# A change to a kernel

A Trainium2 kernel in Tile. Each change is traced through the code before it is run; then its result is given, and at the end why.

## The inputs

From the reference program:

~~~python
D_MODEL = 1024
BATCH = 1
SEQ = 512
DEPTH = 1
DEC_BATCH = 8
DEC_SEQ = 4
PAST_LEN = 512
PAGE_SIZE = 128
D_MIX = D_MODEL
H_ATT = 4
ATT_DQ = 64
ATT_KDIM = 2 * ATT_DQ
ATT_DV = D_MIX // 2 // H_ATT
H_ML = 4
ML_DH = D_MIX // 2 // H_ML
FFN_DIM = 2816
NUM_BUCKETS = 32
MAX_DISTANCE = 128
Q_BLOCK = 128
MLSTM_CHUNK = 64
EPS = 1e-6
D_IN = H_ATT * (2 * ATT_KDIM + ATT_DV) + 4 * H_ML * ML_DH + 2 * H_ML
kernel_name = 'hymba_diffattn_mlstm_macaron_step'
_drawn_inputs = setup_inputs
def setup_inputs(seed: int = 0) -> dict:
    key = jax.random.key(seed)
    ks = jax.random.split(key, 24)
    n_pages = PAST_LEN // PAGE_SIZE
    n_used = DEC_BATCH * n_pages
    n_phys = n_used + n_used // 4
    def nrm(k, shape, s):
        return jax.random.normal(k, shape, jnp.float32) * s
    x_prompt = nrm(ks[0], (BATCH, SEQ, D_MODEL), 1.0)
    x_sample = nrm(ks[1], (DEC_BATCH, DEC_SEQ, D_MODEL), 1.0)
    cache_k = nrm(ks[2], (DEPTH, n_phys, PAGE_SIZE, H_ATT, ATT_KDIM), 1.0)
    cache_v = nrm(ks[3], (DEPTH, n_phys, PAGE_SIZE, H_ATT, ATT_DV), 1.0)
    state_C = nrm(ks[4], (DEPTH, DEC_BATCH, H_ML, ML_DH, ML_DH), 0.1)
    state_n = nrm(ks[5], (DEPTH, DEC_BATCH, H_ML, ML_DH), 0.1)
    state_m = nrm(ks[6], (DEPTH, DEC_BATCH, H_ML), 1.0)
    page_table = jax.random.permutation(ks[7], n_phys)[:n_used].reshape(DEC_BATCH, n_pages).astype(jnp.int32)
    rel_bias = nrm(ks[8], (NUM_BUCKETS, H_ATT), 0.5)
    norm_gains = 1.0 + nrm(ks[9], (DEPTH, 6, D_MODEL), 0.05)
    ffn_w_gate = nrm(ks[10], (DEPTH, 2, D_MODEL, FFN_DIM), D_MODEL ** -0.5)
    ffn_w_up = nrm(ks[11], (DEPTH, 2, D_MODEL, FFN_DIM), D_MODEL ** -0.5)
    ffn_w_down = nrm(ks[12], (DEPTH, 2, FFN_DIM, D_MODEL), FFN_DIM ** -0.5)
    w_in = nrm(ks[13], (DEPTH, D_MODEL, D_IN), D_MODEL ** -0.5)
    b_i = nrm(ks[14], (DEPTH, 1, H_ML), 0.1)
    b_f = jnp.linspace(3.0, 6.0, H_ML, dtype=jnp.float32)[None, None, :] + nrm(ks[15], (DEPTH, 1, H_ML), 0.1)
    b_gates = jnp.concatenate([b_i, b_f], axis=1)
    lam_q = nrm(ks[16], (DEPTH, 2, ATT_DQ), 0.1)
    lam_k = nrm(ks[17], (DEPTH, 2, ATT_DQ), 0.1)
    attn_norm = 1.0 + nrm(ks[18], (DEPTH, ATT_DV), 0.05)
    mlstm_norm = 1.0 + nrm(ks[19], (DEPTH, ML_DH), 0.05)
    w_out = nrm(ks[20], (DEPTH, D_MIX, D_MODEL), D_MIX ** -0.5)
    return {'x_prompt': x_prompt, 'x_sample': x_sample, 'cache_k': cache_k, 'cache_v': cache_v,
            'state_C': state_C, 'state_n': state_n, 'state_m': state_m, 'page_table': page_table,
            'rel_bias': rel_bias, 'norm_gains': norm_gains, 'ffn_w_gate': ffn_w_gate, 'ffn_w_up': ffn_w_up,
            'ffn_w_down': ffn_w_down, 'w_in': w_in, 'b_gates': b_gates, 'lam_q': lam_q, 'lam_k': lam_k,
            'attn_norm': attn_norm, 'mlstm_norm': mlstm_norm, 'w_out': w_out}
def setup_inputs(seed=0):
    import zlib
    import numpy as np
    out = dict(_drawn_inputs(seed))
    spreads = {}
    factors = {'lam_q': 8.0, 'lam_k': 15.978, 'mlstm_norm': 2.971, 'attn_norm': 3.76}
    for name, (base, spread) in spreads.items():
        noise = np.random.default_rng([zlib.crc32(name.encode()), seed]).standard_normal(out[name].shape)
        drawn = base * np.exp(spread * noise) if base else spread * noise
        out[name] = __import__('jax').numpy.asarray(drawn.astype(out[name].dtype))
    for name, factor in factors.items():
        out[name] = (out[name] * factor).astype(out[name].dtype)
    return out
~~~

## The kernel

This version passes the check below. Parts that the changes do not touch are left out, as marked.

~~~python
import math
from contextlib import ExitStack
import numpy as np
import concourse.bass as bass
import concourse.tile as tile
from concourse import mybir
from concourse.bass import IndirectOffsetOnAxis
F32 = mybir.dt.float32
F32R = mybir.dt.float32r
I32 = mybir.dt.int32
AF = mybir.ActivationFunctionType
ALU = mybir.AluOpType
AX = mybir.AxisListType
PSUM = bass.MemoryType.PSUM
D = 1024
SEQ = 512
NB = 8
NT = 4
NS = NB * NT
T = SEQ + NS
HA = 288
HB = T - HA
BLOCKS = (((0, 128), (128, 128), (256, 32)), ((288, 128), (416, 128)))
PAST = 512
PAGE = 128
NPG = PAST // PAGE
H = 4
DH = 128
DQ = 64
FFN = 2816
KT = D // 128
KF = FFN // 128
LATE = 10
WK = 4
A_STEPS = 5
KEPT = 3
# ... lines 37 to 44 stand in the diff
NEG = -1.0e30
LAM0 = 0.8 - 0.6 * math.exp(-0.3 * 0)
def _bucket(n):
    n = np.maximum(n, 0)
    me = NBK // 2
    ratio = np.maximum(n, me).astype(np.float32) / np.float32(me)
    large = me + (np.log(ratio).astype(np.float32) / np.float32(math.log(MAXD / me))
                  * np.float32(NBK - me)).astype(np.int32)
    return np.where(n < me, n, np.minimum(large, NBK - 1))
class _Pack:
    def __init__(self):
        self.cols = {}
        self.parts = []
        self.w = 0
    def add(self, name, a):
        a = np.asarray(a, np.float32)
        self.cols[name] = (self.w, a.shape[0], a.shape[1])
        self.parts.append((self.w, a))
        self.w += a.shape[1]
    def array(self):
# ... lines 65 to 68 left out
def _constants():
    P = np.arange(128)
    base = _Pack()
    base.add("ident", np.eye(128))
# ... lines 73 to 108 left out
class _Side:
# ... lines 110 to 117 left out
    def add(self, name, gen):
        self.queues[name].append(gen)
    def step(self, *names):
        for name in names or self.queues:
            q, act = self.queues[name], self.active[name]
            while q and len(act) < self.width[name]:
                act.append(q.pop(0))
# ... lines 125 to 133 left out
def _take(gen, n):
    for _ in range(n):
# ... lines 136 to 139 left out
class _Builder:
    def __init__(self, tc, ins, outs, ctx):
# ... lines 142 to 146 left out
        self.cb, self.cm, self.cs = _constants()
    def cols(self, half):
        return slice(0, HA) if half == 0 else slice(HA, T)
    def hw(self, half):
        return HA if half == 0 else HB
    def load_raw(self, src, cols):
        nk = src.shape[1]
        t = self.raw.tile([128, 8, 256], F32, name="raw")
        self.nc.sync.dma_start(out=t[:, 0:nk, 0:cols], in_=src)
        return t
    def split(self, raw, nk, c0, pool=None):
        nc = self.nc
        w = []
        for k0 in range(0, nk, WK):
# ... lines 161 to 163 left out
            nc.scalar.copy(out=wh[:, 0:n], in_=s)
# ... lines 165 to 169 left out
    def mm3(self, ps, w, xh, xl, k0, first, last):
        nc = self.nc
        for k, (wh, wl) in enumerate(w):
            st = first and k == 0
            sp = last and k0 + k == last - 1
# ... lines 175 to 183 left out
    def smp_tile(self, half):
        return self.smp.tile([128, 512], F32, name="smp")[:, 0:self.hw(half)]
    def ps_tile(self):
        return self.aux.tile([128, 512], F32, name="aux")
    def table(self):
        self.tc.keep_in_program_order(self.nc.scalar.preload_act_table_set("natural_log_exp_and_others"))
    def rstd_act(self, src, dim, out):
        nc = self.nc
        n = out.shape[0]
        nc.scalar.activation(out=out, in_=src, func=AF.Ln, scale=1.0 / dim, bias=self.eps[0:n, 0:1])
        nc.scalar.activation(out=out, in_=out, func=AF.Exp, scale=-0.5)
    def rstd(self, ss, n, out):
        ps = self.ps_tile()
        self.nc.tensor.matmul(ps[:, 0:n], lhsT=self.ones, rhs=ss, start=True, stop=True)
        self.rstd_act(ps[:, 0:n], D, out)
    def h_tiles(self, half):
        n = self.hw(half)
        return [self.h8.tile([128, KT, HA], F32R, name="h8")[:, :, 0:n] for _ in range(2)]
# ... lines 202 to 229 left out
    def post_evac(self, ps, m, half, gi, first, hold=False):
# ... lines 231 to 267 left out
    def ffn_first(self, li, between=None):
        raws = [self.raw.tile([128, 8, 256], F32, name="raw") for _ in range(2)]
        for sub in range(2):
            cs = slice(sub * 128, sub * 128 + 128)
            for t, w in zip(raws, self.ffn_views(li)):
                self.nc.sync.dma_start(out=t[:, :, cs], in_=w[:, :, cs])
# ... lines 274 to 276 left out
    def ffn_weights(self, li, first=None, skip=0):
        wg, wu, _ = self.ffn_views(li)
        for mc in range(KF // 2):
            cs = slice(mc * 256, mc * 256 + 256)
            if mc == 0:
                rg, ru = first or self.ffn_first(li)
            else:
                rg, ru = self.load_raw(wg[:, :, cs], 256), self.load_raw(wu[:, :, cs], 256)
# ... lines 285 to 290 left out
    def u_tiles(self, li, ctx):
        up = ctx.enter_context(self.tc.tile_pool(name="u%d" % li, bufs=1))
        fp = ctx.enter_context(self.tc.tile_pool(name="ft%d" % li, bufs=2))
        return up.tile([128, KF, T], F32R, name="uh%d" % li), self.u_rows(up, li, 0, KF - LATE), fp
    def u_rows(self, pool, li, m0, m1):
        t = pool.tile([128, m1 - m0, T], F32R, name="ul%d_%d" % (li, m0))
        return [t[:, m, :] for m in range(m1 - m0)]
    def ffn(self, li, hs, ws, gpost, finish, before=None, u=None, lead=None, done=None):
# ... lines 299 to 301 left out
        def weight():
            return ready.pop(0) if ready else next(gen)
        with ExitStack() as ctx:
            uh, ul, fp = u or self.u_tiles(li, ctx)
            sgs = {}
            def gate_out(pg, m, half, early=False):
                n = self.hw(half)
                sg = fp.tile([128, HA], F32, name="sg", bufs=3)[:, 0:n]
                nc.vector.tensor_tensor(out=sg, in0=pg, in1=self.rs(hs, half), op=ALU.mult)
# ... lines 311 to 319 left out
            def upper_out(pu, m, half):
                sl = self.cols(half)
                sg = sgs.pop((m, half))
# ... lines 323 to 325 left out
                nc.scalar.copy(out=uh[:, m, sl], in_=uu)
                nc.vector.tensor_tensor(out=ul[m][:, sl], in0=uu, in1=uh[:, m, sl].bitcast(F32), op=ALU.subtract)
            def gate(m, half, w):
                pg = self.acc_tile(half)
                _run(self.mmh(pg, w, hs, half))
                gate_out(pg, m, half)
# ... lines 332 to 335 left out
            w = [weight() for _ in range(3)]
            pg, pu, pn = done or (self.acc_tile(0), self.smp_tile(0), self.smp_tile(0))
            if not lead:
                first = [self.mmh(p, x, hs, 0) for p, x in zip((pg, pu, pn), w)]
# ... lines 340 to 346 left out
            for k in range(KT):
                if k == (6 if lead else 1):
                    self.rs(hs, 0)
                    gate_out(pg, 0, 0, True)
# ... lines 351 to 372 left out
            self.post_tiles(self.h8, "h8")
            groups = [(k0, min(WK, KF - k0)) for k0 in range(0, KF, WK)]
            def tiles(m):
                cs = slice(m * 128, m * 128 + 128)
                ra = self.raw.tile([128, 16, 128], F32, name="raw")
                nc.sync.dma_start(out=ra, in_=wd[:, 0:16, cs])
                rb = self.raw.tile([128, 16, 128], F32, name="raw")
                nc.sync.dma_start(out=rb[:, 0:6, :], in_=wd[:, 16:22, cs])
# ... lines 381 to 403 left out
    def next_h(self, gi, weights, take):
        hs = [None, None]
        ws = (weights, [])
        def steps():
# ... lines 408 to 410 left out
            ws[1].append(next(weights))
            with self.tc.issue_after(self.last_evac):
                ws[1].extend(next(weights) for _ in range(take - 1))
# ... lines 414 to 419 left out
    def memory(self):
        nc, tc, ec = self.nc, self.tc, self.ctx.enter_context
        self.per = ec(tc.tile_pool(name="per", bufs=1))
        self.h8 = ec(tc.tile_pool(name="h8", bufs=4))
# ... lines 424 to 428 left out
        self.aux = ec(tc.tile_pool(name="auxp", bufs=3, space=PSUM))
        self.smp = ec(tc.tile_pool(name="smpp", bufs=2, space=PSUM))
        per = self.per
        self.X = per.tile([128, KT, T], F32, name="X")
        self.base = per.tile([128, self.cb.w], F32, name="base")
        self.ident = self.base[:, 0:128]
# ... lines 435 to 439 left out
    def setup(self):
# ... lines 441 to 452 left out
        for kk in range(2):
            cs = slice(kk * 512, kk * 512 + 512)
            for b, (t0, n) in enumerate(BLOCKS[0]):
                nc.sync.dma_start(out=xt[0:n, b, cs], in_=xp[t0:t0 + n, cs])
        def second():
            for b, (t0, n) in enumerate(BLOCKS[1]):
                n0 = min(t0 + n, SEQ) - t0
# ... lines 460 to 463 left out
        nc.tensor.transpose(gp[:, 0:48], gt, self.ident[0:48, 0:48])
# ... lines 465 to 470 left out
        def turn(half, k):
            c0 = half * HA
            ps = self.acc_tile(0) if half == 0 and k in (3, 4) else self.ps_tile()
            for b, (t0, n) in enumerate(BLOCKS[half]):
                nc.tensor.transpose(ps[:, t0 - c0:t0 - c0 + n], xt[0:n, 3 * half + b, k * 128:k * 128 + 128],
                                    self.ident[0:n, 0:n])
# ... lines 477 to 481 left out
        def copy(half, k, f):
            f(out=self.X[:, k, self.cols(half)], in_=xps.pop((half, k)))
# ... lines 484 to 486 left out
        ps = self.acc_tile(0), self.smp_tile(0), self.smp_tile(0)
# ... lines 488 to 492 left out
        jobs = {"t": turn, "h": parts, "w": split, "m": step, "s": sums,
                "a": lambda *a: copy(*a, nc.scalar.copy), "d": lambda *a: copy(*a, nc.vector.tensor_copy)}
# ... lines 495 to 503 left out
    def bias_windows(self, space):
        nc = self.nc
        o, r, w = self.cs.cols["oh"]
# ... lines 507 to 510 left out
        ps = self.ps_tile()
# ... lines 512 to 517 left out
    def mix_consts(self, mp, gk):
# ... lines 519 to 522 left out
        w = self.cs.cols["oh"][0]
# ... lines 524 to 531 left out
        pt = gk.tile([128, NB * NPG], I32, name="pt")
        pf = i["page_table"].rearrange("b n -> (b n)")
        nc.gpsimd.dma_start(out=pt, in_=bass.AP(tensor=pf.tensor, offset=pf.offset, ap=[[0, 128], [1, NB * NPG]]))
# ... lines 535 to 538 left out
        def scv(name):
            o, r, w = self.cs.cols[name]
# ... lines 541 to 558 left out
        ps = self.ps_tile()
# ... lines 560 to 566 left out
        ptf = gk.tile([128, NB * NPG], F32, name="ptf")
        nc.vector.tensor_copy(out=ptf, in_=pt)
        nc.vector.tensor_scalar(out=ptf, in0=ptf, scalar1=float(PAGE), scalar2=mcv("pcol"), op0=ALU.mult, op1=ALU.add)
        self.idx = mp.tile([128, NB * NPG], I32, name="idx")
# ... lines 571 to 578 left out
    def gate_weights(self):
# ... lines 580 to 584 left out
        for k0 in range(0, KT, WK):
            wh = self.wt.tile([128, WK, 128], F32R, name="wh")
            nc.gpsimd.memset(wh.bitcast(F32), 0.0)
            for a in range(2):
                s = raw[:, k0:k0 + WK, a * 4:a * 4 + 4]
                d, e = (slice(b, b + 4) for b in (a * 32, 64 + a * 32))
                nc.scalar.copy(out=wh[:, :, d], in_=s)
# ... lines 592 to 604 left out
    def gates(self, mp, gk, ig, lf):
# ... lines 606 to 614 left out
        e = gk.tile([H, T], F32, name="e")
# ... lines 616 to 620 left out
        m = gk.tile([H, T], F32, name="m")
# ... lines 622 to 624 left out
        S = slice(SEQ, T)
        nc.vector.tensor_tensor_scan(b[:, S], self.scv("rstm"), lf[:, S], 0.0, ALU.mult, ALU.add)
        nc.vector.tensor_tensor_scan(m[:, 0:SEQ], lf[:, 0:SEQ], ig[:, 0:SEQ], 0.0, ALU.add, ALU.max)
# ... lines 628 to 637 left out
        nc.gpsimd.dma_start(out=self.o["m_prompt"].rearrange("l o h -> h (l o)"), in_=m[:, SEQ - 1:SEQ])
# ... lines 639 to 641 left out
        row_r = gk.tile([H, T], F32, name="row_r")
        w = gk.tile([H, T], F32, name="row_w")
        nc.vector.tensor_tensor(out=row_r, in0=b, in1=m, op=ALU.subtract)
        nc.vector.tensor_copy(out=w[:, 0:128], in_=row_r[:, 0:128])
        nc.vector.tensor_tensor(out=w[:, 128:512].rearrange("h (c t) -> h c t", c=3),
                                in0=row_r[:, 128:512].rearrange("h (c t) -> h c t", c=3),
                                in1=m[:, 0:384].rearrange("h (c t) -> h c t", c=3)[:, :, 127:128].to_broadcast([H, 3, 128]),
                                op=ALU.add)
        nc.vector.tensor_tensor(out=w[:, S].rearrange("h (b t) -> h b t", b=NB),
                                in0=row_r[:, S].rearrange("h (b t) -> h b t", b=NB),
                                in1=m0.unsqueeze(2).to_broadcast([H, NB, NT]), op=ALU.add)
        nc.scalar.activation(out=w, in_=w, func=AF.Exp)
        ce = gk.tile([36, T], F32, name="ce")
        nc.vector.memset(ce, 0.0)
        nc.vector.tensor_tensor(out=ce[0:4], in0=ig, in1=b, op=ALU.subtract)
        nc.scalar.activation(out=ce[32:36], in_=m, func=AF.Exp, scale=-1.0)
        self.rw = mp.tile([36, 2, SEQ], F32R, name="rw")
        nc.gpsimd.memset(self.rw.bitcast(F32), 0.0)
        for a, row in enumerate((row_r, w)):
            nc.scalar.copy(out=self.rw[0:4, a, :], in_=row[:, 0:SEQ])
            nc.vector.tensor_tensor(out=self.rw[32:36, a, :], in0=row[:, 0:SEQ], in1=self.rw[0:4, a, :].bitcast(F32),
                                    op=ALU.subtract)
        self.sel36 = mp.tile([36, H, 128], F32R, name="sel36")
        nc.vector.tensor_copy(out=self.sel36, in_=self.scv("sel36").rearrange("p (h x) -> p h x", h=H))
        yield
        yield
        ps = self.ps_tile()
        for c in range(5):
            n = 128 if c < 4 else NS
            nc.tensor.transpose(ps[0:n, c * 36:c * 36 + 36], ce[:, c * 128:c * 128 + n], self.ident[0:36, 0:36])
        pv = ps[:, 0:144].rearrange("p (c x) -> p c x", c=4)
        self.ccol = mp.tile([128, 4, H], F32, name="ccol")
        nc.vector.tensor_copy(out=self.ccol, in_=pv[:, :, 0:H])
        self.ecol = mp.tile([128, 4, H], F32, name="ecol")
        nc.vector.tensor_copy(out=self.ecol, in_=pv[:, :, 32:32 + H])
        cs = gk.tile([NS, H], F32, name="ccols")
        nc.vector.tensor_copy(out=cs, in_=ps[0:NS, 144:144 + H])
        ex = gk.tile([H, 3, H, NS], F32, name="ex")
        dl = self.scv("delta").rearrange("a (h t) -> a h t", h=H)
        es = gk.tile([H, NS], F32, name="es")
        nc.scalar.activation(out=es, in_=m[:, S], func=AF.Exp, scale=-1.0)
        for a, row in enumerate((row_r[:, S], w[:, S], es)):
            nc.vector.tensor_tensor(out=ex[:, a], in0=dl, in1=row.unsqueeze(1).to_broadcast([H, H, NS]), op=ALU.mult)
        yield
        ps = self.ps_tile()
        nc.tensor.matmul(ps[:, 0:256], lhsT=ones[0:H, :], rhs=ex[:, 0:2].rearrange("a b h t -> a (b h t)"), start=True, stop=True)
        nc.tensor.matmul(ps[:, 256:257], lhsT=ex[:, 2].rearrange("a h t -> a (h t)"), rhs=ones[0:H, 0:1], start=True, stop=True)
        self.sw = mp.tile([128, H, NS], F32, name="sw")
        nc.vector.tensor_copy(out=self.sw, in_=ps[:, 128:256].rearrange("p (h t) -> p h t", h=H))
# ... lines 691 to 693 left out
        nc.vector.tensor_tensor(out=ds, in0=ps[0:NS, 0:128].rearrange("p (h t) -> p h t", h=H),
                                in1=cs.unsqueeze(2).to_broadcast([NS, H, NS]), op=ALU.add)
# ... lines 696 to 704 left out
        ps = self.ps_tile()
        nc.tensor.transpose(ps[:, 0:NS], nst, self.ident[0:NS, 0:NS])
# ... lines 707 to 711 left out
    def proj_half(self, w, hs, dst, half, scale):
        ps = self.acc_tile(half)
        _run(self.mmh(ps, w, hs, half))
        self.proj_out(ps, hs, dst, half, scale)
    def proj_out(self, ps, hs, dst, half, scale):
        nc = self.nc
        r = self.rs(hs, half)
        d = dst[:, self.cols(half)]
# ... lines 720 to 722 left out
    def proj_to(self, w, hs, dst, scale):
        for half in range(2):
            self.proj_half(w, hs, dst, half, scale)
            yield
    def tok_major(self, src, dst):
        nc = self.nc
        ps = self.ps_tile()
        for b in range(4):
            nc.tensor.transpose(ps[:, b * 128:b * 128 + 128], src[:, b * 128:b * 128 + 128], self.ident)
        nc.scalar.copy(out=dst, in_=ps.rearrange("p (b d) -> p b d", b=4))
    def head_out(self, y, rows, which):
        nc = self.nc
        ps = self.ps_tile()
        nc.tensor.transpose(ps[:, 0:128], y, self.ident)
        nc.vector.tensor_scalar(out=rows, in0=ps[:, 0:128], scalar1=self.hg[:, which:which + 1], scalar2=None, op0=ALU.mult)
    def attn_head(self, h, k, v, side):
        nc = self.nc
        hd = self.hd
        kt = hd.tile([128, 4, 128], F32, name="kt")
        vt = hd.tile([128, 4, 132], F32, name="vt")
        for qb in range(4):
            side.add("attn", self.attn_block(h, qb, self.X[:, 4 + h, :], k, vt))
        self.tok_major(v, vt[:, :, 0:128])
        nc.gpsimd.dma_start(out=self.o["v_prompt"][0, 0].rearrange("(b p) h d -> p b h d", p=128)[:, :, h, :],
                            in_=vt[:, :, 0:128])
        yield
        self.tok_major(k, kt)
        nc.gpsimd.dma_start(out=self.o["k_prompt"][0, 0].rearrange("(b p) h d -> p b h d", p=128)[:, :, h, :], in_=kt)
        nc.gpsimd.tensor_copy(out=self.kas[:, h, :], in_=k[:, SEQ:T])
        nc.gpsimd.tensor_copy(out=self.vas[:, h, :], in_=v[:, SEQ:T])
        self.new_keys += 1
    def qz_diag(self, c, h):
        a = self.qz[c * 64:c * 64 + 64, 0, h, 4 * c:4 * c + 4]
        return bass.AP(tensor=a.tensor, offset=a.offset, ap=[a.ap[0], [4 * H * 32, 2], [H * 32 + 8, 4], [1, NT]])
    def attn_block(self, h, qb, q, k, vt):
        nc = self.nc
        wk = self.wk
        n = (qb + 1) * 128
        P = []
        z = wk.tile([128, 6], F32, name="z", bufs=6)
        for c in range(2):
            ps = self.ps_tile()
            nc.tensor.matmul(ps[:, 0:n], lhsT=q[c * 64:c * 64 + 64, qb * 128:qb * 128 + 128],
                             rhs=k[c * 64:c * 64 + 64, 0:n], start=True, stop=True)
            L = wk.tile([128, 512], F32, name="L", bufs=4)
            f = max(n - 256, 0)
            strip = self.strip[:, h, :]
            if f:
                nc.vector.tensor_tensor_reduce(L[:, 0:f], ps[:, 0:f], strip[:, 0:1].to_broadcast([128, f]), 1.0, -3.0e38,
                                               ALU.add, ALU.max, z[:, 4 + c:5 + c])
            nc.vector.tensor_tensor_reduce(L[:, f:n], ps[:, f:n], strip[:, 256 - n + f:256], 1.0,
                                           z[:, 4 + c:5 + c] if f else -3.0e38, ALU.add, ALU.max, z[:, c:c + 1])
            nc.vector.tensor_scalar_mul(z[:, c:c + 1], z[:, c:c + 1], -1.0)
            nc.scalar.activation(out=L[:, 0:n], in_=L[:, 0:n], func=AF.Exp, bias=z[:, c:c + 1],
                                 accum_out=z[:, 2 + c:3 + c])
            P.append(L)
        nc.vector.reciprocal(out=z[:, 2:4], in_=z[:, 2:4])
        nc.vector.tensor_tensor(out=z[:, 3:4], in0=z[:, 3:4], in1=self.nlam, op=ALU.mult)
        nc.vector.tensor_scalar(out=P[1][:, 0:n], in0=P[1][:, 0:n], scalar1=z[:, 3:4], scalar2=None, op0=ALU.mult)
        nc.vector.scalar_tensor_tensor(out=P[0][:, 0:n], in0=P[0][:, 0:n], scalar=z[:, 2:3], in1=P[1][:, 0:n],
                                       op0=ALU.mult, op1=ALU.add)
        yield
        yield
        ps = self.ps_tile()
        for kb in range(qb + 1):
            nc.tensor.transpose(ps[:, kb * 128:kb * 128 + 128], P[0][:, kb * 128:kb * 128 + 128], self.ident)
        aT = wk.tile([128, 512], F32, name="aT", bufs=2)
        nc.scalar.copy(out=aT[:, 0:n], in_=ps[:, 0:n])
        yield
        po = self.ps_tile()
        for kb in range(qb + 1):
            nc.tensor.matmul(po[:, 0:128], lhsT=aT[:, kb * 128:kb * 128 + 128], rhs=vt[:, kb, 0:128],
                             start=kb == 0, stop=kb == qb)
        y = wk.tile([128, 128], F32, name="y", bufs=3)
        nc.scalar.activation(out=y, in_=po[:, 0:128], func=AF.Square, accum_out=z[:, 4:5])
        self.rstd_act(z[:, 4:5], DH, z[:, 4:5])
        nc.vector.tensor_scalar(out=y, in0=po[:, 0:128], scalar1=z[:, 4:5], scalar2=None, op0=ALU.mult)
        yield
        self.head_out(y, self.X[:, h, qb * 128:qb * 128 + 128], 0)
    def attn_samples(self):
        nc = self.nc
# ... lines 804 to 846 stand in the diff
                    yield
                for src, dst, name in ((self.vas, vtok, "v_sample"), (self.kas, None, "k_sample")):
                    ps = self.smp.tile([128, 512], F32, name="smp")
# ... lines 850 to 856 stand in the diff
            Ls = self.pg.tile([128, PAST + NS], F32, name="Ls", bufs=1)
            z = wk.tile([128, 6], F32, name="z", bufs=6)
            f = PAST - 128
            nc.vector.tensor_tensor_reduce(Ls[:, 0:f], lg[:, 0:f], self.sbias[:, 0:1].to_broadcast([128, f]), 1.0, -3.0e38,
                                           ALU.add, ALU.max, z[:, 3:4])
            nc.vector.tensor_tensor_reduce(Ls[:, f:PAST], lg[:, f:PAST], self.sbias[:, 0:128], 1.0, z[:, 3:4], ALU.add, ALU.max, z[:, 0:1])
            ln = self.smp.tile([128, 512], F32, name="smp")
            for j in range(4):
                for h in range(H):
                    nc.tensor.matmul(ln[32 * h:32 * h + 32, 0:NS], lhsT=self.qz[:, 4 * g + j, h, :], rhs=self.kas[:, h, :],
                                     start=j == 0, stop=j == 3, tile_position=(0, 32 * h))
            nc.vector.tensor_tensor_reduce(Ls[:, PAST:PAST + NS], ln[:, 0:NS], self.sbnew[:, g, :], 1.0, z[:, 0:1],
                                           ALU.add, ALU.max, z[:, 1:2])
            nc.vector.tensor_scalar_mul(z[:, 1:2], z[:, 1:2], -1.0)
            nc.scalar.activation(out=Ls, in_=Ls, func=AF.Exp, bias=z[:, 1:2], accum_out=z[:, 2:3])
            nc.vector.reciprocal(out=z[:, 2:3], in_=z[:, 2:3])
            nc.vector.tensor_tensor(out=z[:, 2:3], in0=z[:, 2:3], in1=self.lamsel, op=ALU.mult)
            s2 = self.pg.tile([128, 128], F32, name="s2", bufs=1)
            nc.vector.tensor_scalar(out=s2, in0=self.mcv("sel2"), scalar1=z[:, 2:3], scalar2=None, op0=ALU.mult)
            yield
            ps = self.smp.tile([128, 512], F32, name="smp")
            for pg in range(NPG):
                nc.tensor.matmul(ps[:, pg * 128:pg * 128 + 128], lhsT=Ls[:, pg * 128:pg * 128 + 128], rhs=s2,
                                 start=True, stop=True)
            aT = self.pg.tile([128, 512], F32, name="saT", bufs=1)
            nc.scalar.copy(out=aT, in_=ps)
            ps2 = self.smp.tile([128, 512], F32, name="smp")
            nc.tensor.matmul(ps2[0:NS, 0:128], lhsT=Ls[:, PAST:PAST + NS], rhs=s2, start=True, stop=True)
            an = self.pg.tile([NS, 128], F32, name="san", bufs=1)
            nc.scalar.copy(out=an, in_=ps2[0:NS, 0:128])
            yield
            po = self.smp.tile([128, 512], F32, name="smp")
            for j in range(4):
                sj = slice(32 * j, 32 * j + 32)
                nc.tensor.matmul(po[sj, :], lhsT=an[:, sj], rhs=vtok, start=True, stop=False, tile_position=(0, 32 * j))
            for pg in range(NPG):
                for j in range(4):
                    sj = slice(32 * j, 32 * j + 32)
                    nc.tensor.matmul(po[sj, :], lhsT=aT[:, pg * 128 + 32 * j:pg * 128 + 32 * j + 32], rhs=vps[j],
                                     start=False, stop=pg == NPG - 1, tile_position=(0, 32 * j))
                if pg < NPG - 1:
                    vps = [page(1, 4 * g + j, pg + 1) for j in range(4)]
                yield
                yield
            y = wk.tile([128, 128], F32, name="y", bufs=3)
# ... lines 902 to 905 left out
            y2 = wk.tile([128, 128], F32, name="y", bufs=3)
# ... lines 907 to 910 left out
            ps = self.smp.tile([128, 512], F32, name="smp")
            nc.tensor.transpose(ps[:, 0:128], y, self.ident)
            src = ps[:, 0:128].rearrange("p (j x) -> p j x", j=4)[:, :, 0:16].rearrange("p j (h t) -> p h j t", h=H)
            dst = self.X[:, 0:H, SEQ + 16 * g:SEQ + 16 * g + 16].rearrange("p h (j t) -> p h j t", j=4)
            nc.vector.tensor_scalar(out=dst, in0=src, scalar1=self.hg[:, 0:1], scalar2=None, op0=ALU.mult)
            yield
    def ml_norm(self, num, den, e, n, z):
        nc = self.nc
        nc.scalar.activation(out=z[:, 0:1], in_=den, func=AF.Abs)
        nc.vector.tensor_tensor(out=z[:, 0:1], in0=z[:, 0:1], in1=e, op=ALU.max)
        nc.vector.reciprocal(out=z[:, 0:1], in_=z[:, 0:1])
        y = self.wk.tile([128, 128], F32, name="y", bufs=3)
        nc.scalar.activation(out=y, in_=num, func=AF.Square, scale=z[:, 0:1], accum_out=z[:, 1:2])
        self.rstd_act(z[:, 1:2], DH, z[:, 1:2])
        nc.vector.tensor_scalar(out=y, in0=num, scalar1=z[:, 0:1], scalar2=z[:, 1:2], op0=ALU.mult, op1=ALU.mult)
        return y
    def ml_head(self, h, q, k, v):
        nc = self.nc
        hd, wk = self.hd, self.wk
        kt = hd.tile([128, 4, 128], F32, name="kt")
        vt = hd.tile([128, 4, 132], F32, name="vt")
# ... lines 932 to 938 stand in the diff
            nc.scalar.activation(out=E[:, c, :], in_=E[:, c, :], func=AF.Exp, bias=self.ccol[:, c, h:h + 1])
        self.tok_major(k, kt)
# ... lines 941 to 947 stand in the diff
        self.tok_major(v, vt[:, :, 0:128])
        yield
        ps = self.ps_tile()
        for c in range(4):
            s = slice(c * 128, c * 128 + 128)
            nc.tensor.matmul(ps[:, s], lhsT=k[:, s], rhs=q[:, s], start=True, stop=True)
        for c in range(4):
            nc.vector.tensor_scalar(out=kt[:, c, :], in0=kt[:, c, :], scalar1=E[:, c, 127:128], scalar2=None, op0=ALU.mult)
        pt = E
        nc.vector.tensor_tensor(out=pt, in0=ps.rearrange("p (c t) -> p c t", c=4), in1=E, op=ALU.mult)
        yield
        C = None
        last = None
        for c in range(4):
            s = slice(c * 128, c * 128 + 128)
            kv = self.ps_tile()
            nc.tensor.matmul(kv[:, 0:130], lhsT=kt[:, c, :], rhs=vt[:, c, 0:130], start=True, stop=True)
            Cn = wk.tile([128, 132], F32, name="C")
            if c == 0:
                nc.vector.tensor_copy(out=Cn[:, 0:130], in_=kv[:, 0:130])
            else:
                nc.vector.scalar_tensor_tensor(out=Cn[:, 0:130], in0=C[:, 0:130], scalar=fw[:, c:c + 1], in1=kv[:, 0:130],
# ... lines 970 to 972 left out
            if c:
                nc.tensor.matmul(num[:, 0:130], lhsT=qw[:, s], rhs=C[:, 0:130], start=False, stop=True)
            z = wk.tile([128, 6], F32, name="z", bufs=6)
            y = self.ml_norm(num[:, 0:128], num[:, 128:129], self.ecol[:, c, h:h + 1], 128, z)
            if last:
                self.head_out(*last)
            last = (y, self.X[:, 4 + h, s], 1)
            C = Cn
            yield
        self.head_out(*last)
        nc.gpsimd.dma_start(out=self.o["C_prompt"][0, 0, h], in_=C[:, 0:128])
        nc.vector.tensor_copy(out=self.nnew[:, NS + h:NS + h + 1], in_=C[:, 128:129])
        if h == H - 1:
            ps = self.ps_tile()
            nc.tensor.transpose(ps[0:H, 0:128], self.nnew[:, NS:NS + H], self.ident)
            nst = wk.tile([128, 128], F32, name="y", bufs=3)[0:H, :]
            nc.vector.tensor_copy(out=nst, in_=ps[0:H, 0:128])
            nc.gpsimd.dma_start(out=self.o["n_prompt"][0, 0], in_=nst)
    def ml_state(self):
        nc = self.nc
        sC = self.i["state_C"][0]
        for h in range(H):
            for q2 in range(2):
                C = self.pg.tile([128, 4, 132], F32, name="cs", bufs=3)
                nc.gpsimd.dma_start(out=C[:, :, 0:128], in_=sC[4 * q2:4 * q2 + 4, h].rearrange("b d e -> d b e"))
                nc.gpsimd.tensor_copy(out=C[:, :, 128:130],
                                      in_=self.ncol[:, 16 * q2:16 * q2 + 16].rearrange("p (b h) -> p b h", h=H)[:, :, h:h + 1].to_broadcast([128, 4, 2]))
                yield C
    def ml_sample_head(self, h):
        nc = self.nc
        wk = self.wk
        maskb = self.mcv("maskb")
        oC = self.o["C_sample"][0]
        ahead = [next(self.states), next(self.states)]
        ps = self.ps_tile()
        for a in range(2):
            nc.tensor.transpose(ps[0:NS, a * 128:a * 128 + 128], self.sm[:, 1 + a, h, :], self.ident)
        nc.tensor.matmul(ps[0:NS, 256:256 + NS], lhsT=self.sm[:, 1, h, :], rhs=self.sm[:, 0, h, :], start=True, stop=True)
        ks = wk.tile([NS, 128], F32, name="ks", bufs=1)
        nc.vector.tensor_scalar(out=ks, in0=ps[0:NS, 0:128], scalar1=self.wss[:, h:h + 1], scalar2=None, op0=ALU.mult)
        vs = wk.tile([NS, 132], F32, name="vs", bufs=1)
        nc.vector.memset(vs[:, 128:130], 1.0)
        nc.vector.tensor_copy(out=vs[:, 0:128], in_=ps[0:NS, 128:256])
        b0, b1, b2 = (slice(a * NS, a * NS + NS) for a in range(3))
        kr = wk.tile([3 * NS, 128], F32R, name="kr", bufs=1)
        for b in (b0, b2):
            nc.scalar.copy(out=kr[b], in_=ks)
        nc.vector.tensor_tensor(out=kr[b1], in0=ks, in1=kr[b0].bitcast(F32), op=ALU.subtract)
        vr = wk.tile([3 * NS, 128], F32R, name="vr", bufs=1)
        for b in (b0, b1):
            nc.scalar.copy(out=vr[b], in_=vs[:, 0:128])
        nc.vector.tensor_tensor(out=vr[b2], in0=vs[:, 0:128], in1=vr[b0].bitcast(F32), op=ALU.subtract)
        p = wk.tile([NS, NS], F32, name="ps")
# ... lines 1026 to 1028 left out
        nc.vector.tensor_tensor(out=bass.AP(tensor=a.tensor, offset=a.offset, ap=[a.ap[0], [NS + NT, NB], [1, NT]]),
                                in0=self.sm[:, 0, h, :].rearrange("p (b t) -> p b t", b=NB), in1=w, op=ALU.mult)
# ... lines 1031 to 1033 left out
        for q2 in range(2):
            C = ahead[q2]
            for bb in range(4):
                b = 4 * q2 + bb
                nc.tensor.matmul(ns[0:NS, 0:130], lhsT=self.qwm[:, b, :], rhs=C[:, bb, 0:130], start=False, stop=b == NB - 1)
        nc.scalar.copy(out=self.nsb[32 * h:32 * h + 32, 0:130], in_=ns[0:NS, 0:130])
        yield
        for q2 in range(2):
            C = ahead[q2]
            vb = self.pg.tile([3 * NS, 4, 128], F32R, name="vb", bufs=1)
# ... lines 1044 to 1048 left out
            for bb in range(4):
                b = 4 * q2 + bb
                nc.vector.scalar_tensor_tensor(out=C[:, bb, 0:128], in0=C[:, bb, 0:128], scalar=w[:, b, NT - 1:NT],
                                               in1=kv[:, bb * 128:bb * 128 + 128], op0=ALU.mult, op1=ALU.add)
            nc.gpsimd.dma_start(out=oC[4 * q2:4 * q2 + 4, h].rearrange("b d e -> d b e"), in_=C[:, :, 0:128])
        ps = self.ps_tile()
# ... lines 1055 to 1059 left out
    def ml_sample_end(self):
        nc = self.nc
        z = self.wk.tile([128, 6], F32, name="z", bufs=6)
        y = self.ml_norm(self.nsb[:, 0:128], self.nsb[:, 128:129], self.ecs, 128, z)
        yield
        ps = self.ps_tile()
        nc.tensor.transpose(ps[:, 0:128], y, self.ident)
        nc.vector.tensor_scalar(out=self.X[:, H:2 * H, SEQ:T], in0=ps[:, 0:128].rearrange("p (h t) -> p h t", h=H),
                                scalar1=self.hg[:, 1:2], scalar2=None, op0=ALU.mult)
        nc.tensor.transpose(ps[0:NS, 128:256], self.nnew[:, 0:NS], self.ident)
        nst = self.wk.tile([128, 128], F32, name="y", bufs=3)[0:NS, :]
# ... lines 1071 to 1074 left out
        ps = self.acc_tile(half)
# ... lines 1076 to 1090 left out
    def mix(self, hs, ws, gpost, finish, before):
        nc, tc = self.nc, self.tc
        gen, ready = ws
        def weight():
            return ready.pop(0) if ready else next(gen)
        xd = tc.dram_tile([128, KT, T], F32, name="x_keep")
# ... lines 1097 to 1104 left out
        side.queue("smp", 1)
        with ExitStack() as ctx:
            ec = ctx.enter_context
            mp = self.mp = ec(tc.tile_pool(name="mixp", bufs=1))
            hdp = tc.tile_pool(name="hd", bufs=2, side="right")
            self.hd = hdp.__enter__()
            gkp = tc.tile_pool(name="gk", bufs=1)
            def project(*jobs):
                for dst, scale in jobs:
                    yield from self.proj_to(weight(), hs, dst, scale)
            def tile_of(name):
                return self.hd.tile([128, T], F32, name=name)
            def run(g, steps=1, marks=()):
                for _ in g:
                    with ExitStack() as after:
                        for ins in marks:
                            after.enter_context(tc.issue_after(ins))
                        for _ in range(steps):
# ... lines 1123 to 1125 left out
            with gkp as gk:
                side.add("prep", self.mix_consts(mp, gk))
                side.step()
                ig = gk.tile([H, T], F32, name="ig")
                lf = gk.tile([H, T], F32, name="lf")
                k, v = tile_of("k"), tile_of("v")
                w = [weight() for _ in range(3)]
                def gate_rows(ps, half):
                    r, sl = self.rs(hs, half), self.cols(half)
                    low = self.tmp.tile([128, HA], F32, name="sqe")[0:36, 0:self.hw(half)]
                    nc.scalar.copy(out=low, in_=ps[64:100])
# ... lines 1137 to 1139 left out
                for half in range(2):
# ... lines 1141 to 1155 left out
                    for p, dst, scale in ((ps[1], aq[0], asc), (ps[2], k, None)):
                        mark = self.proj_out(p, hs, dst, half, scale)
                side.add("prep", self.gates(mp, gk, ig, lf))
                side.add("prep", self.bias_new(mp))
                run(project((v, None), *((aq[h], asc) for h in range(1, 1 + NQ))), GSTEP, (self.last_mm, mark.ins))
                side.drain()
            self.wk = ec(tc.tile_pool(name="wk", bufs=2))
            self.pg = ec(tc.tile_pool(name="pg", bufs=2))
            self.qz = mp.tile([128, NB, H, 32], F32, name="qz")
            nc.gpsimd.memset(self.qz, 0.0)
            self.kas = mp.tile([128, H, NS], F32, name="kas")
            self.vas = mp.tile([128, H, NS], F32, name="vas")
            self.sm = mp.tile([128, 3, H, NS], F32, name="sm")
            self.qwm = mp.tile([128, NB, NS], F32, name="qwm")
            nc.gpsimd.memset(self.qwm, 0.0)
            self.nsb = mp.tile([128, 132], F32, name="nsb")
            self.nnew = mp.tile([128, NS + H], F32, name="nnew")
            self.states = self.ml_state()
            self.new_keys = 0
            side.add("prep", self.attn_head(0, k, v, side))
            run(project(*((aq[h], asc) for h in range(1 + NQ, H))))
            for h in range(H):
                for c in range(2):
                    nc.gpsimd.tensor_copy(
                        out=self.qz_diag(c, h),
                        in_=aq[h][c * 64:c * 64 + 64, SEQ:T].rearrange("p (g j t) -> p g j t", g=2, j=4))
            side.add("smp", self.attn_samples())
            for h in range(1, H):
                k, v = tile_of("k"), tile_of("v")
                run(project((k, None), (v, None)))
                side.add("prep", self.attn_head(h, k, v, side))
            for h in range(H):
                qkv = [tile_of(n) for n in "qkv"]
                run(project(*zip(qkv, (None, msc, None))))
                side.add("ml", self.ml_head(h, *qkv))
                for a, src in enumerate(qkv):
                    nc.gpsimd.tensor_copy(out=self.sm[:, a, h, :], in_=src[:, SEQ:T])
                side.add("mls", self.ml_sample_head(h))
            side.add("mls", self.ml_sample_end())
            og = []
            ogs = mp.tile([128, H, NS], F32, name="ogs")
            for h in range(H):
                w = weight()
                og.append(tile_of("qkvq"[h]))
                for half in range(2):
                    self.out_gate(w, hs, half, og[h])
                    side.step()
                    for _ in range(MLX):
                        side.step("ml")
                nc.gpsimd.tensor_copy(out=ogs[:, h, :], in_=og[h][:, SEQ:T])
            for q in ("ml", "prep", "attn"):
                side.drain_queue(q)
            def gated(c0, c1):
                for h in range(H):
                    y = self.X[:, H + h, c0:c1]
                    nc.vector.tensor_tensor(out=y, in0=y, in1=og[h][:, c0:c1], op=ALU.mult)
            gated(0, HA)
            gated(HA, SEQ)
            hdp.__exit__(None, None, None)
            yp = tc.tile_pool(name="y8", bufs=2, side="right")
# ... lines 1216 to 1218 left out
            def mixed(half):
                a, b = self.h_tiles(half)
                for k in range(KT):
                    y = self.X[:, k, self.cols(half)]
                    nc.scalar.copy(out=a[:, k, :], in_=y)
                    nc.vector.tensor_tensor(out=b[:, k, :], in0=y, in1=a[:, k, :].bitcast(F32), op=ALU.subtract)
                ms.append((a, b, None))
            def tiles(last, pool):
                for m in range(last):
# ... lines 1228 to 1231 left out
            ws = [next(gen) for _ in range(KEPT)]
# ... lines 1233 to 1239 left out
            for i in range(KT):
                mat(i, *ws[max(0, i + KEPT - KT)], 0)
                if i < KT - KEPT:
                    ws.pop(0)
                    ws.append(next(gen))
                side.step()
            side.drain()
            y = self.X[:, H:2 * H, SEQ:T]
            nc.vector.tensor_tensor(out=y, in0=y, in1=ogs, op=ALU.mult)
            mixed(1)
        with tc.tile_pool(name="wt2", bufs=(KT - KEPT) * KT // WK) as pool:
# ... lines 1251 to 1261 left out
    def final(self):
# ... lines 1263 to 1265 left out
        xt = [self.h8.tile([128, 2, D], F32, name="h8") for _ in range(2)]
# ... lines 1267 to 1269 left out
        def plain(t0, n, x, kk):
            ps = self.ps_tile()
            for k in range(4):
                nc.tensor.transpose(ps[0:n, k * 128:k * 128 + 128], self.X[:, kk * 4 + k, t0:t0 + n], self.ident)
            nc.scalar.copy(out=x[:, kk * 512:kk * 512 + 512], in_=ps[0:n, :])
# ... lines 1275 to 1280 left out
        def turn(half, i, kk, ks):
            t0, n, _ = blocks[half][i]
            c0 = t0 - half * HA
            if (half, i, kk) not in tps:
                tps[half, i, kk] = self.ps_tile() if half and i else self.smp.tile([128, 512], F32, name="smp")
            for k in ks:
                nc.tensor.transpose(tps[half, i, kk][0:n, k * 128:k * 128 + 128],
                                    self.yt[half][:, kk * 4 + k, c0:c0 + n], self.ident)
        def out(half, i, kk, r, dma):
            t0, n, x = blocks[half][i]
            xv = x[:, kk * 512:kk * 512 + 512]
            nc.vector.scalar_tensor_tensor(out=xv, in0=tps.pop((half, i, kk))[0:n, :], scalar=r, in1=xv,
                                           op0=ALU.mult, op1=ALU.add)
            n0 = min(t0 + n, SEQ) - t0
            cs = slice(kk * 512, kk * 512 + 512)
            if n0 < n:
                nc.scalar.dma_start(out=ys[:, cs], in_=xv[n0:n])
            dma.dma_start(out=yp[t0:t0 + n0, cs], in_=xv[0:n0])
        def sums(half, i, ss, out, start, stop):
            t0, n, _ = blocks[half][i]
# ... lines 1301 to 1317 left out
        ps = self.acc.tile([128, 512], F32, name="acc")
# ... lines 1319 to 1344 left out
_OUTS = [('y_prompt', (1, SEQ, D)), ('y_sample', (NB, NT, D)),
         ('k_prompt', (1, 1, SEQ, H, 128)), ('v_prompt', (1, 1, SEQ, H, 128)),
# ... lines 1347 to 1367 left out
~~~

## The check

Each version is built for the chip and then run in the instruction-level simulator with its race detector on. The run must end, and the outputs must be finite and agree with the reference within bounds. A version can fail by a data race, a semaphore race, a deadlock, NaN or inf, wrong values, a read of memory that it has not written, or a refusal by the build. The simulator fills memory that was never written with NaN and refuses most reads of bytes that still belong to an earlier tile. Tile gives a tile its slot at its first write; tiles of one tag take their slots in the order in which the code first writes them, while other ready work may be reordered; a deadlock over slots is found when the kernel is built. The race detector takes semaphore waits and drains, with what follows from them, as order. Queue order serves between TensorE's matmuls and transposes, except in the row-tile case below; on another engine it does not order a compute instruction's write after an earlier compute instruction's read, whatever the distance. It also counts as data races, when nothing orders them, two engines on one PSUM bank and 32-partition quadrant, reads included; two matmuls from different row tiles of one tiling mode into one bank and quadrant; and two Pool instructions in which different Q7 cores both read or both write the same 16 partitions, the cores being counted from each operand's start partition. A wait on an engine's compute instruction covers its earlier compute instructions. Most reads of SBUF or PSUM bytes last written under another tensor's name are refused, padding included.

## Change 1, to the kernel above

~~~diff
--- before.py
+++ after.py
@@ -37,8 +37,9 @@
 TAIL = 3
 SETUP = "t00 t01 t02 t03 t04 h00 h01 a00 h02 a01 t05 h03 a02 t06 t07 w00 m04 h04 w04 w10 d03 h05 a05 m14 h06 w14 d04 a06 h07 a07 t10 t11 m04 t12 m14 w20 w24 h10 d10 m21 t13 h11 d11 m21 t14 h12 d12 m21 t15 h13 d13 m21 t16 h14 d14 m21 t17 h15 d15 m21 h16 d16 m21 h17 d17 m21 s01"
 MLX = 1
-NQ = 3
-GSTEP = 1
+NQ = 2
+GSTEP = 2
+AHEAD = 3
 NBK = 32
 MAXD = 128
 EPS = 1e-6
@@ -804,43 +805,39 @@
         wk = self.wk
         caches = [self.i[n][0].rearrange("n p h d -> (n p) (h d)") for n in ("cache_k", "cache_v")]
         def page(which, b, pg):
-            if which:
-                t = self.pg.tile([128, 512], F32, name="pgv", bufs=4)
-            else:
-                t = self.pg.tile([128, 512], F32, name="pgin", bufs=3)
+            t = self.pg.tile([128, 512], F32, name="pgin", bufs=7)
             nc.gpsimd.indirect_dma_start(out=t[:, 0:512], out_offset=None, in_=caches[which],
                                          in_offset=IndirectOffsetOnAxis(ap=self.idx[:, b * NPG + pg:b * NPG + pg + 1], axis=0))
             return t[:, 0:512]
         vtok = self.mp.tile([NS, H, 128], F32, name="vas_tok")
-        todo = [(g, pg, j) for g in range(2) for pg in range(NPG) for j in range(4)]
-        ahead = [page(0, 4 * g + j, pg) for g, pg, j in todo[:2]]
+        todo = [(g, 2 * p + e, j) for g in range(2) for p in range(NPG // 2) for j in range(4) for e in range(2)]
+        ahead = [page(0, 4 * g + j, pg) for g, pg, j in todo[:AHEAD]]
         dm = self.mcv("dmask")
         for g in range(2):
             lg = self.smp.tile([128, 512], F32, name="smp")
             last = None
-            def scores(pg, j, kT):
+            def scores(p, j, kT):
                 for h in range(H):
-                    nc.tensor.matmul(lg[32 * h:32 * h + 32, pg * 128:pg * 128 + 128], lhsT=self.qz[:, 4 * g + j, h, :],
-                                     rhs=kT[:, h * 128:h * 128 + 128], start=j == 0, stop=j == 3,
-                                     tile_position=(0, 32 * h))
-            for pg in range(NPG):
+                    nc.tensor.matmul(lg[32 * h:32 * h + 32, p * 256:p * 256 + 256], lhsT=self.qz[:, 4 * g + j, h, :],
+                                     rhs=kT[:, h, :], start=j == 0, stop=j == 3, tile_position=(0, 32 * h))
+            for p in range(NPG // 2):
                 for j in range(4):
-                    kp = ahead.pop(0)
-                    i = todo.index((g, pg, j)) + 2
-                    if i < len(todo):
-                        ahead.append(page(0, 4 * todo[i][0] + todo[i][2], todo[i][1]))
-                    ps = self.smp.tile([128, 512], F32, name="smp")
-                    for h in range(H):
-                        nc.tensor.transpose(ps[:, h * 128:h * 128 + 128], kp[:, h * 128:h * 128 + 128], self.ident)
-                    kT = self.pg.tile([128, 512], F32, name="pgT", bufs=2)
-                    nc.scalar.copy(out=kT, in_=ps)
+                    kT = self.pg.tile([128, H, 256], F32, name="pgT", bufs=1)
+                    for e in range(2):
+                        kp = ahead.pop(0)
+                        i = todo.index((g, 2 * p + e, j)) + AHEAD
+                        if i < len(todo):
+                            ahead.append(page(0, 4 * todo[i][0] + todo[i][2], todo[i][1]))
+                        ps = self.smp.tile([128, 512], F32, name="smp")
+                        for h in range(H):
+                            nc.tensor.transpose(ps[:, h * 128:h * 128 + 128], kp[:, h * 128:h * 128 + 128], self.ident)
+                        nc.scalar.copy(out=kT[:, :, e * 128:e * 128 + 128], in_=ps.rearrange("p (h k) -> p h k", h=H))
                     if last:
                         scores(*last)
-                    last = (pg, j, kT)
-                    if j % 2:
-                        yield
-                if pg == NPG - 2:
-                    vps = [page(1, 4 * g + jj, 0) for jj in range(4)]
+                    last = (p, j, kT)
+                    if p == 1 and j == 1:
+                        vps = [page(1, 4 * g + jj, 0) for jj in range(4)]
+                    yield
             scores(*last)
             if g == 0:
                 while self.new_keys < H:
@@ -850,7 +847,7 @@
                     for h in range(H):
                         nc.tensor.transpose(ps[0:NS, h * 128:h * 128 + 128], src[:, h, :], self.ident)
                     if dst is None:
-                        dst = self.pg.tile([128, 512], F32, name="pgT", bufs=2)[0:NS, :].rearrange("p (h d) -> p h d", h=H)
+                        dst = self.pg.tile([128, H, 256], F32, name="pgT", bufs=1)[0:NS, :, 0:128]
                     nc.scalar.copy(out=dst, in_=ps[0:NS, :].rearrange("p (h d) -> p h d", h=H))
                     nc.gpsimd.dma_start(out=self.o[name][0].rearrange("b t h d -> (b t) h d"), in_=dst)
                     yield
@@ -932,7 +929,7 @@
         nc.vector.memset(vt[:, :, 128:130], 1.0)
         br = self.ps_tile()
         nc.tensor.matmul(br, lhsT=self.sel36[:, h, :], rhs=self.rw[:, 0, :], start=True, stop=True)
-        E = wk.tile([128, 4, 128], F32, name="E", bufs=2)
+        E = wk.tile([128, 512], F32, name="L", bufs=4).rearrange("p (c t) -> p c t", c=4)
         nc.vector.tensor_tensor(out=E, in0=br.rearrange("p (c t) -> p c t", c=4),
                                 in1=self.mcv("tri").unsqueeze(1).to_broadcast([128, 4, 128]), op=ALU.add)
         for c in range(4):
@@ -941,7 +938,7 @@
         yield
         bw = self.ps_tile()
         nc.tensor.matmul(bw, lhsT=self.sel36[:, h, :], rhs=self.rw[:, 1, :], start=True, stop=True)
-        qw = wk.tile([128, 512], F32, name="E", bufs=2)
+        qw = wk.tile([128, 512], F32, name="L", bufs=4)
         nc.vector.tensor_tensor(out=qw[:, 128:512], in0=q[:, 128:512], in1=bw[:, 128:512], op=ALU.mult)
         fw = wk.tile([128, 4], F32, name="fw")
         nc.vector.tensor_copy(out=fw, in_=bw.rearrange("p (c t) -> p c t", c=4)[:, :, 127])
~~~

### Trace

1. Hunks in diff order.
 - Constants: `NQ` 3 to 2, `GSTEP` 1 to 2, new `AHEAD = 3`. They alter how many q projections run inside the `gk` scope and how many side steps follow each.
 - `page`: tags `pgv` (4 slots) and `pgin` (3 slots) become one tag `pgin` with 7 slots of 2 KiB.
 - `todo`: order becomes (g, p, j, e) with page 2p+e, and the prefetch goes from 2 to `AHEAD`.
 - `scores` and its loop: `kT` becomes [128, H, 256] under `pgT` with one slot. Two `smp` PSUM tiles fill it, and the score matmuls write 256 columns of `lg`.
 - `k_sample` staging: `pgT` in the new shape, sliced `[0:NS, :, 0:128]`.
 - `ml_head`: `E` and `qw` move from tag `E` (2 slots) to tag `L` (4 slots).

2. Constants. `run(project(*((aq[h], asc) for h in range(1 + NQ, H))))` now covers h=3, and the earlier call covers h=1 and 2, so each head is projected once. With `NQ = 3` the second range was empty. `GSTEP = 2` only moves side work earlier. The side scheduler's body and queue widths are partly left out; nothing printed breaks here.

3. Space. In `pg`, pages and transposes were 4·2 + 3·2 + 2·2 = 18 KiB per partition. They are now 7·2 + 1·4 = 18 KiB. In `wk`, tag `E` drops 2·2 = 4 KiB and `L` keeps its slots. No growth appears.

4. Are 7 page slots enough? `ahead` starts with entries 0, 1, 2. At p=1, j=1 entries 10 and 11 are popped and entries up to 14 are requested, so 12, 13, 14 are live. The four `vps` pages bring the count to 7. At j=2, e=0 entry 12 is popped and 15 is requested. It waits for the slot of 12, whose transposes follow and need nothing from page 15. After g=0, pages 16, 17, 18 and four `vps` are live. Each refill `vps = [page(1, 4 * g + j, pg + 1) ...]` waits for matmuls coded before it. The last trip, entry 31, gives i=34 and requests nothing. The page count closes.

5. Are the indices and accumulation right? `todo.index((g, 2 * p + e, j))` meets the tuples in the order in which they were generated, so `ahead.pop(0)` returns the matching page. `scores` for p=0 writes columns 0 to 255, and p=1 writes 256 to 511. That is 512 fp32 in all, one bank. `start=j == 0` for p=1 clears the bank's bits in that quadrant, but by the lag of one the p=0 group has already had its j=3 matmul. The PSUM page of the Trainium skill says that `first_mm` clears bits, not data, so the p=0 scores survive. The values would be right.

6. Can one `pgT` slot serve the lag? `last = (p, j, kT)` keeps the old `kT` for the next trip. There the new tile is written by `nc.scalar.copy(out=kT[:, :, e * 128:e * 128 + 128], ...)`, twice, before `if last: scores(*last)` reads the old one. The first copy therefore needs the release of the old `kT`, and that release depends on matmuls coded later. Reordering could rescue this only if those matmuls can run first.

7. Run the first trips, with `smp` at `bufs=2`, space PSUM. `lg = self.smp.tile(...)` takes no slot at that call; its first write is in `scores`.
 - j=0: `last` is None. `ps`(e=0) and `ps`(e=1) are transposed, copied into kT0 and released. No scores are issued, so `lg` still has no slot.
 - j=1, e=0: four transposes write a third `ps`, which takes one `smp` slot. Its copy goes to kT1, which needs the only `pgT` slot, held by kT0.
 - j=1, e=1: a fourth `ps` is first-written and takes the other `smp` slot. Its copy also targets kT1 and waits as well.
 - then `scores(0, 0, kT0)`: its first matmul is the first write of `lg`, the next tile of tag `smp`.

8. Is `lg` able to get a slot? Both `smp` slots belong to the two `ps` tiles, and each is released only after its copy into kT1. Those copies need kT0 released, which needs `scores(0, 0, kT0)`, which needs a slot for `lg`. First writes of one tag follow code order, so `lg` cannot go ahead of the fourth `ps`. The cycle is closed: `ps` → kT1 → kT0's release → `scores` → `lg` → `ps`.

9. Might an earlier `smp` tile change this? Other `smp` users only hold slots for a while and can add none; two slots is the ceiling. In the code before the change, kT1 had a second `pgT` slot, so the copy at j=1 ran, its `ps` was released, and `lg` found a slot. The removal of that second slot is what closes the loop. No value or timing enters, so every schedule meets it.

10. The `k_sample` staging. `dst` takes the `pgT` slot after `scores(*last)`, so every reader of the previous tile is coded earlier. `dst` is 32 rows of H by 128 and matches the copy's shape; the DMA reads only written bytes. Nothing is added here.

11. Tag `L` shared. `E` and `qw` may hold two slots through a head, while `attn_block` needs two, with P[1] released within its first stage. With two blocks in flight, one waiting score tile in `aux` leaves slots for the older block's transposes. With more blocks this could jam too, but the widths are in omitted lines, so nothing is concluded. The view gives `E` the same [128, 4, 128] shape, and columns 128 to 511 of `qw` are written before use, as before.

12. Weighing. Pages, indices, accumulation and space hold. The single `pgT` slot, with `lg` first written behind two `ps` tiles in a two-slot tag, gives a cycle at g=0, p=0, j=1 that no reordering opens. A slot deadlock is found while the kernel is built, so it precedes any question of values or races. The forecast is a deadlock.

Verdict before the run: it deadlocks (chance of passing: 4 in 100).

### Result

The version deadlocked.

~~~text
DeadlockException: Deadlock detected!
Tile vs_7348 (needed by I-7349, InstMemset from kernel.py::1011) is waiting for a slot of tag 'vs' (without tag= or offset=, a tile's tag is its name) of pool 'wk' (bufs=1); all of that tag's slots are held by vs_6856.
Tile cs_7339 (needed by I-7340, InstDMACopy from kernel.py::994) is waiting for a slot of tag 'cs' (without tag= or offset=, a tile's tag is its name) of pool 'pg' (bufs=3); all of that tag's slots are held by cs_6844, cs_6847, cs_7336.
Tile pgT_5609 (needed by I-5619, InstTensorCopy from kernel.py::834) is waiting for a slot of tag 'pgT' (without tag= or offset=, a tile's tag is its name) of pool 'pg' (bufs=1); all of that tag's slots are held by pgT_5538.
Tile smp_5537 (needed by I-5630, InstMatmult from kernel.py::821) is waiting for a slot of tag 'smp' (without tag= or offset=, a tile's tag is its name) of pool 'smpp' (bufs=2); all of that tag's slots are held by smp_5614, smp_5624.
Tile pgin_5856 (needed by I-5859, InstDMACopy from kernel.py::809) is waiting for a slot of tag 'pgin' (without tag= or offset=, a tile's tag is its name) of pool 'pg' (bufs=7); all of that tag's slots are held by pgin_5549, pgin_5610, pgin_5620, pgin_5680, pgin_5690, pgin_5750, pgin_5760.
Tile h8_8903 (needed by I-8905, InstTensorCopy from kernel.py::1220) is waiting for a slot of tag 'h8' (without tag= or offset=, a tile's tag is its name) of pool 'h8' (bufs=4); all of that tag's slots are held by h8_4514, h8_4515, h8_4821, h8_4822.
Tile vt_7468 (needed by I-7469, InstMemset from kernel.py::929) is waiting for a slot of tag 'vt' (without tag= or offset=, a tile's tag is its name) of pool 'hd' (bufs=2); all of that tag's slots are held by vt_6387, vt_6828.
Tile aux_6838 (needed by I-6839, InstMatmult from kernel.py::732) is waiting for a slot of tag 'aux' (without tag= or offset=, a tile's tag is its name) of pool 'auxp' (bufs=3); all of that tag's slots are held by aux_6811, aux_6817, aux_6830.
[cut]
~~~

## Trying a fix

Steps 7 and 8 found this fault: pgT_5609 waits for the only `pgT` slot, held by pgT_5538, while smp_5537, which is `lg`, waits behind smp_5614 and smp_5624. The lagged scores must come before the new `kT` is filled; this needs no second 4 KiB slot.

~~~diff
--- before.py
+++ after.py
@@ -823,4 +823,6 @@
             for p in range(NPG // 2):
                 for j in range(4):
+                    if last:
+                        scores(*last)
                     kT = self.pg.tile([128, H, 256], F32, name="pgT", bufs=1)
                     for e in range(2):
@@ -833,6 +835,4 @@
                             nc.tensor.transpose(ps[:, h * 128:h * 128 + 128], kp[:, h * 128:h * 128 + 128], self.ident)
                         nc.scalar.copy(out=kT[:, :, e * 128:e * 128 + 128], in_=ps.rearrange("p (h k) -> p h k", h=H))
-                    if last:
-                        scores(*last)
                     last = (p, j, kT)
                     if p == 1 and j == 1:
~~~

Every reader of the old `kT` is now coded before the copies into the new one. `lg` is first written after both j=0 `ps` tiles, whose copies need nothing later, and leaves one `smp` slot for the following transposes. Space, page counts and accumulation order stay. The main risk is the one that step 11 left open: `E` and `qw` holding two of four `L` slots beside attention blocks whose queue width is not printed. Chance of passing: 74 in 100.

The patched version passed the check.

The run confirms that issuing the lagged scores before the new `kT` is written cures the fault with one `pgT` slot, and that sharing tag `L` does not jam this build; the patched version was not run on a chip. It changes the order: each trip's scores now stand before the next trip's transposes and copies instead of behind them, and the `yield` still parts them from their own copies. The rest of the change stays.

## Why change 1 failed

The deciding rule comes from the check's text: a tile takes its slot at its first write, and tiles of one tag are first written in code order. So `lg` counts from `scores`, not from its `tile` call. Before the change, the second `pgT` slot and the single `ps` tile per trip let each copy run and left a slot for `lg`.

On a chip. The build stops while the instructions are being ordered, so no program exists and nothing reaches a chip.

The trace in hindsight. Steps 7 and 8 decided it: both waits that they derive, the copy into the second `kT` and the first write of `lg`, stand in the message. Step 9 names only the removed `pgT` slot as what closes the loop. The second `ps` tile per trip is needed too: with one, `lg` could take the other `smp` slot, and its scores would free the old `kT`. Step 11 left the shared tag `L` open. The patched version keeps that sharing and passed, so it does not deadlock here.

To carry over. When a staging tag is cut to one slot while its reader lags a trip, list which tiles are first written between the new copy and the old tile's last read, and check that the reader's own output tile can still get a slot in its tag.
